# A change to a kernel

A Trainium2 kernel in raw Bass. Each change is traced through the code before it is run; then its result is given, and at the end why.

## The inputs

From the reference program:

~~~python
D_MODEL = 1024
BATCH = 1
SEQ = 512
DEPTH = 1
CTX_LEN = 256
GRID_W = 64
CHUNK = 64
N_DIR = 2
GLA_HEADS = 4
GLA_DK = 64
GLA_DV = 128
GLA_RANK = 16
GLA_TAU = 16.0
GLA_QK = GLA_HEADS * GLA_DK
GLA_V = GLA_HEADS * GLA_DV
GDN_HEADS = 4
GDN_DK = 128
GDN_DV = 128
GDN_QK = GDN_HEADS * GDN_DK
GDN_V = GDN_HEADS * GDN_DV
CONV_K = 3
CONV_CH = 2 * GDN_QK + GDN_V
EPS = 1e-6
SPLIT_SIZES = (GLA_QK, GLA_QK, GLA_V, GLA_V, N_DIR * GLA_RANK,
               GDN_QK, GDN_QK, GDN_V, GDN_V, N_DIR * GDN_HEADS, N_DIR * GDN_HEADS,
               2 * D_MODEL)
D_IN = sum(SPLIT_SIZES)
DEPTH_2 = 2
HEAD_DIM = 64
NSA_HEADS = 4
NSA_KV_HEADS = 1
CMP_LEN = 32
CMP_STRIDE = 16
CMP_HIDDEN = 128
SEL_BLOCK = 64
SEL_TOP = 16
NSA_WINDOW = 512
MLA_HEADS = 4
MLA_Q_RANK = 256
MLA_KV_RANK = 128
MLA_NOPE = 64
MLA_ROPE = 32
MLA_V = 64
ROPE_THETA = 10000.0
SWA_HEADS = 8
SWA_KV_HEADS = 1
SWA_WINDOW = 128
REL_BUCKETS = 32
REL_MAX_DIST = 512
N_BIAS_HEADS = NSA_HEADS + SWA_HEADS
NEG = -1e30
def setup_inputs(seed=0):
    out = dict(first_inputs(seed))
    for name, value in second_inputs(seed + 1).items():
        if name != "x":
            out[name + "_2"] = value
    return out
def setup_inputs(seed=0):
    import zlib
    import numpy as np
    out = dict(_drawn_inputs(seed))
    spreads = {}
    factors = {'c_ctx': 2.693,
     'gla_ub': 5.999,
     'gla_onorm': 4.464,
     'gdn_onorm': 4.427,
     'b_gate': 4.251,
     'mla_q_norm_2': 3.016,
     'swa_sinks_2': 6.147}
    for name, (base, spread) in spreads.items():
        noise = np.random.default_rng([zlib.crc32(name.encode()), seed]).standard_normal(out[name].shape)
        drawn = base * np.exp(spread * noise) if base else spread * noise
        out[name] = __import__('jax').numpy.asarray(drawn.astype(out[name].dtype))
    for name, factor in factors.items():
        out[name] = (out[name] * factor).astype(out[name].dtype)
    return out
~~~

## The kernel

This version passes the check below. Parts that the changes do not touch are left out, as marked.

~~~python
import itertools
import numpy as np
import concourse.bass as bass
from concourse import mybir
F32 = mybir.dt.float32
ACT = mybir.ActivationFunctionType
ALU = mybir.AluOpType
AX = mybir.AxisListType
EPS = 1e-6
NEG = -1e30
AQ, AK, AV, AG, ALR, BQ, BK, BV, BG, BB, MG = 0, 256, 512, 1024, 1536, 1568, 2080, 2592, 3104, 3616, 3632
N_Q, N_KV, N_G, M_CQ, M_CKV, M_KR, S_Q, S_KV, ZC = 0, 256, 640, 652, 908, 1036, 1068, 1580, 1708
C_ID, C_SEL, C_TRI, C_ONES, C_BLK, C_LVL, C_NST, C_INC, C_EYE, C_ROPE, C_OK, C_REV, C_HEAD, C_FOLD, C_BB = 0, 128, 130, 386, 514, 642, 1410, 1538, 1666, 1730, 1858, 1859, 1987, 1991, 2023
C_N = 2039
class Count:
    def __init__(self):
        self.n, self.at, self.final = 0, {}, False
# ... lines 18 to 26 left out
        self.at[name] = self.n
# ... lines 28 to 31 left out
    def __init__(self, eng, sem=None, count=None):
        self.go, self.sem, self.count, self.seen = eng, sem, count, {}
    def wait_ge(self, sem, value):
        if value > self.seen.get(sem, 0):
            self.seen[sem] = value
            self.go.wait_ge(sem, value)
# ... lines 38 to 42 left out
class Banks:
    def __init__(self, banks):
        self.banks, self.k, self.ring, self.of, self.before, self.emptied = banks, 0, list(range(8)), {}, {}, {}
    def begin(self):
        self.k, self.ring, self.now = 0, list(range(8)), {}
    def take(self, t, *name, bank=None):
        b = bank
        if b is None:
            b = self.ring[self.k % len(self.ring)]
            self.k += 1
        if b in self.now:
            for sem, value in self.emptied.get(self.now[b], ()):
                t.wait_ge(sem, value)
        self.now[b] = name
        self.of[name] = b
        return self.banks[b]
    def __getitem__(self, name):
        return self.banks[self.of.get(name, 0)]
    def empty(self, sem, count, *name):
        self.emptied[name] = self.emptied.get(name, ()) + ((sem, count.n),)
def program(nc, I, out):
    nc_allow = nc.allow_non_contiguous_dma(reason="small strided loads")
    nc_allow.__enter__()
    sv, sa, sg, st = (nc.alloc_semaphore(f"{e}_finished") for e in ("vector", "scalar", "gpsimd", "tensor"))
    nv, na, ng, nt = Count(), Count(), Count(), Count()
# ... lines 68 to 78 left out
    TOT = 53184
    AR = nc.alloc_sbuf_tensor("AR", [128, TOT], F32)
# ... lines 81 to 86 left out
    ps = Banks([nc.alloc_psum_tensor(f"P{i}", [128, 512], F32) for i in range(8)])
    def mm(t, o, l, r, s, p):
        return t.matmul(o, l, r, start=s, stop=p, skip_group_check=True)
# ... lines 90 to 99 left out
        for src, t, n in wl[k]:
# ... lines 101 to 105 left out
        return sum(len(src) if isinstance(src, list) else 1 for src, t, n in wl[k])
# ... lines 107 to 112 left out
        for d, (src, t, n) in zip(wviews(k), wl[k]):
# ... lines 114 to 146 left out
    csv = sb(256).rearrange("p (t j) -> p t j", j=32)
    cst = sb(C_N)
    ident = cst[:, C_ID:C_ID + 128]
# ... lines 150 to 179 left out
    for name, _, k in ROWS:
# ... lines 181 to 206 left out
    def setup_s(s):
        s.go.dma_start(cinv[:, :, 0], I["c"][0].rearrange("(p t) -> p t", t=8)).then_inc(s_c, 16)
        s.go.dma_start(cinv[:, :, 1], I["c_ctx"].rearrange("(p t) -> p t", t=8)).then_inc(s_c, 16)
        s.go.dma_start(cst[:, 0:C_TRI], I["consts"][:, 0:C_TRI]).then_inc(s_cst, 16)
# ... lines 211 to 218 left out
        s.go.dma_start(cst[:, C_TRI:], I["consts"][:, C_TRI:]).then_inc(s_cst2, 16)
# ... lines 220 to 224 left out
    def setup_t(t):
# ... lines 226 to 229 left out
        t.go.transpose(p[:, 128:236], stage2[0:108, 0:128], ident[0:108, 0:108]).then_inc(st, nt("vec"))
        t.wait_ge(s_rl, 16)
        p = ps.take(t, "rl")
        t.go.transpose(p[0:32, 0:12], rl[0:12, 0:32], ident[0:12, 0:12]).then_inc(st, nt("rl"))
# ... lines 234 to 277 left out
    def setup_v(v):
        v.do.memset(csv, 0.0).then_inc(sv, nv("csv"))
# ... lines 280 to 292 left out
        v.do.scalar_tensor_tensor(out=bg, in0=vc("bmod", 8, 8), scalar=1.0, in1=vc("norm_g", 0, 8), op0=ALU.add, op1=ALU.mult).then_inc(sv, nv())
# ... lines 294 to 297 left out
        def turned(k):
            v.wait_ge(st, nt["mod", k])
            v.do.tensor_copy(mrow[:, 512 * k:512 * k + 512], ps["mod", k][:, :]).then_inc(sv, nv("mrow", k))
            ps.empty(sv, nv, "mod", k)
            c = slice(4 * (k % 2), 4 * (k % 2) + 4)
            A_, B_ = (x.rearrange("p (j m) -> p j m", j=2)[:, :, c] for x in (modA, modB))
            bm, g_, bg_ = (x.unsqueeze(1).to_broadcast([128, 2, 4]) for x in (vc("bmod", 4 * (k % 2), 4), vc("norm_g", 4 * (k % 2), 4), bg[:, c]))
            v.wait_ge(st, nt["modT", k])
            pmv = ps["modT", k][:, 0:8].rearrange("p (m j) -> p j m", j=2)
            if k < 2:
                v.do.tensor_tensor(B_, pmv, bm, ALU.add).then_inc(sv, nv("modAB", k))
            else:
                v.do.tensor_tensor(A_, pmv, g_, ALU.mult).then_inc(sv, nv())
                v.do.tensor_tensor(A_, A_, bg_, ALU.add).then_inc(sv, nv("modAB", k))
            ps.empty(sv, nv, "modT", k)
# ... lines 313 to 336 left out
    def setup_a(a):
# ... lines 338 to 344 left out
        a.wait_ge(sv, nv["csv"])
        a.do.activation(csv[:, :, 0:2], cinv, ACT.Silu, bias=0.0, scale=1.0).then_inc(sa, na("silu_c"))
        for i in XROWS:
            a.wait_ge(s_x[i], 16)
            a.do.activation(junk, xsv[:, i, :], ACT.Square, bias=0.0, scale=1.0, accum_out=ss[:, i:i + 1]).then_inc(sa, na("squares", i))
        for m in range(1, 8, 2):
            a.wait_ge(st, nt["hT", m])
            a.do.activation(hT[:, m, :], ps["hT", m][:, :], ACT.Copy, bias=0.0, scale=1.0).then_inc(sa, na())
            ps.empty(sa, na, "hT", m)
        for m in range(1, 8, 2):
            a.wait_ge(st, nt["hC", m])
            a.do.activation(hC[:, m, :], ps["hC", m][:, 0:256], ACT.Copy, bias=0.0, scale=1.0).then_inc(sa, na())
# ... lines 357 to 418 left out
    SH = M(2048).rearrange("p (a c n) -> p a c n", a=2, c=8)
    rmf = rm.rearrange("p a n -> p (a n)")
    SP_ = rmf[:, 0:512].rearrange("p (a k n) -> p a k n", a=2, k=2)
# ... lines 422 to 483 left out
        ps.ring = [0, 1, 2, 3]
# ... lines 485 to 497 left out
        ps.ring = list(range(8))
# ... lines 499 to 554 left out
    def gla_v(v):
        meet(v, "setup")
        def keys_of(a):
            for lo, hi in XC:
                v.wait_ge(st, nt["ak", a, lo])
                v.do.tensor_copy(akT[:, a, lo:hi], ps["ak", a, lo][:, 0:hi - lo]).then_inc(sv, nv())
                ps.empty(sv, nv, "ak", a, lo)
# ... lines 562 to 601 left out
        v.do.scalar_tensor_tensor(out=U[:, qs, :], in0=U[:, qs, :], scalar=0.0, in1=E[:, qs, :], op0=ALU.min, op1=ALU.subtract).then_inc(sv, nv())
# ... lines 603 to 662 left out
    def gla_chain_v(v, hp):
# ... lines 664 to 667 left out
        for step in range(11):
            for n in range(2):
                c = step_of(n, step)
                nx = step_of(n, step + 1)
                dst = SH[:, n, nx - 4, :] if step >= 3 else SP_[:, n, step % 2, :]
                p = ps["ds", hp, step, n]
                v.wait_ge(st, nt["ds", hp, step, n])
                if step == 0:
                    v.do.tensor_copy(dst, p[:, 0:128]).then_inc(sv, nv("s", hp))
# ... lines 677 to 691 left out
    def gla_a(a_):
        meet(a_, "setup")
        def query(a):
            a_.wait_ge(st, nt["aq", a])
            a_.do.activation(aqT[:, a, :], ps["aq", a][:, :], ACT.Copy, bias=0.0, scale=0.125).then_inc(sa, na())
            ps.empty(sa, na, "aq", a)
        def value(a):
            a_.wait_ge(st, nt["av", a])
            a_.do.activation(av[:, a, :], ps["av", a][:, :], ACT.Copy, bias=0.0, scale=1.0).then_inc(sa, na("av", a))
# ... lines 701 to 706 left out
        a_.do.activation(E, U, ACT.Abs, bias=0.0, scale=1.0).then_inc(sa, na())
        a_.do.activation(E, E, ACT.Exp, bias=0.0, scale=-1.0).then_inc(sa, na())
        a_.wait_ge(sv, nv["dt"])
        a_.do.activation(u2, u, ACT.Abs, bias=0.0, scale=1.0).then_inc(sa, na())
        a_.do.activation(u2, u2, ACT.Exp, bias=0.0, scale=-1.0).then_inc(sa, na())
        a_.wait_ge(s_tabs, 32)
        a_.do.activation(tabs[:, 0:8], tabs[:, 0:8], ACT.Exp, bias=0.0, scale=1.0).then_inc(sa, na())
        a_.do.activation(E, E, ACT.Ln, bias=one_c, scale=1.0).then_inc(sa, na())
        a_.do.activation(u2, u2, ACT.Ln, bias=one_c, scale=1.0).then_inc(sa, na("softplus"))
# ... lines 716 to 754 left out
    def gla_ends_a(a_, hp, n, exp):
# ... lines 756 to 759 left out
        for a0, a1 in ((0, 4), (4, 6)):
# ... lines 761 to 763 left out
            a_.do.activation(KN[:, n, a0:a1, :], ps["kn", hp, n, a0][:, 0:128 * (a1 - a0)].rearrange("p (a n) -> p a n", n=128),
                             ACT.Copy, bias=0.0, scale=1.0).then_inc(sa, na("kn", hp, n, a0))
            ps.empty(sa, na, "kn", hp, n, a0)
    def gla_out_a(a_, hp):
        for a in range(4):
            a_.wait_ge(st, nt["oa", hp, a])
            a_.do.activation(oA[:, a, 256 * hp:256 * hp + 256], ps["oa", hp, a][:, 0:256], ACT.Copy, bias=0.0, scale=1.0).then_inc(sa, na())
# ... lines 771 to 810 left out
    def gated_a(a, yT, onorm, name):
        for h in range(4):
            a.wait_ge(st, nt["yT", name, h])
            a.do.activation(yT[:, h, :], ps["yT", name, h][:, :], ACT.Copy, bias=0.0, scale=onorm).then_inc(sa, na("y", name))
# ... lines 815 to 850 left out
    def conv_t(t):
        meet(t, "ya")
        w, = wviews(4)
        for m in range(12):
# ... lines 855 to 864 left out
            if m == 9:
                for k in range(len(segs)):
                    t.wait_ge(sg, ng["square", k])
                    w_ = sqs[k].shape[1]
                    p = ps.take(t, "l2", k)
                    mm(t.go, p[:, 0:w_], ones, sqs[k], True, True).then_inc(st, nt("l2", k))
# ... lines 871 to 876 left out
    def conv_a(a):
        meet(a, "ya")
        def from_psum(m):
            b = m % 2
            mid = cvec[:, 48 + m:49 + m]
            for lo, hi in ((256, 768), (0, 256)) if m >= 4 else ((256, 768),):
                p = ps["conv", m, lo]
                a.wait_ge(st, nt["conv", m, lo])
                a.do.activation(CI[:, b, lo:hi], p[:, 0:hi - lo], ACT.Copy, bias=0.0, scale=1.0).then_inc(sa, na())
                a.do.activation(CO[:, b, lo:hi], p[:, 0:hi - lo], ACT.Copy, bias=0.0, scale=mid).then_inc(sa, na("taps", m))
                ps.empty(sa, na, "conv", m, lo)
        from_psum(0)
        for m in range(12):
# ... lines 890 to 894 left out
            if m == 8:
                for k in range(len(segs)):
                    w_ = sqs[k].shape[1]
                    a.wait_ge(st, nt["l2", k])
                    a.do.activation(sqs[k], ps["l2", k][:, 0:w_], ACT.Ln, bias=eps_c, scale=1.0).then_inc(sa, na())
# ... lines 900 to 969 left out
    S = [D(512).rearrange("p (h d) -> p h d", h=4) for n in range(2)]
# ... lines 971 to 1032 left out
    def delta_t(t):
# ... lines 1034 to 1069 left out
        def turn(n, k_):
            t.wait_ge(sg, ng["a", n, k_])
            p = ps.take(t, "aT", n, k_, bank=next(banks[n]))
            for h, c in BLOCKS:
                x = mm(t.go, p[rows(h), blk_of(h, c)], Ad[n][k_ % 2][rows(h), blk_of(h, c)], ident[rows(h), rows(h)], True, True)
            x.then_inc(st, nt("aT", n, k_))
# ... lines 1076 to 1079 left out
        def main(n, k_, a):
# ... lines 1081 to 1112 left out
            for h2 in range(2):
# ... lines 1114 to 1120 left out
                x.then_inc(st, nt("ww" if h2 else "ww0", n, k_))
# ... lines 1122 to 1193 left out
    def delta_v(v):
# ... lines 1195 to 1202 left out
        v.do.scalar_tensor_tensor(out=nbe, in0=eg, scalar=-1.0, in1=be, op0=ALU.mult, op1=ALU.mult).then_inc(sv, nv())
# ... lines 1204 to 1218 left out
        def turn(n, k_):
            v.wait_ge(st, nt["aT", n, k_])
            if k_:
                v.wait_ge(st, nt["xx", n, k_ - 1, 5])
            v.do.tensor_tensor(b4(XX[n][:, 0:256]), b4(ps["aT", n, k_][:, 0:256]), mask4(level[n][0]), ALU.mult).then_inc(sv, nv("xt1", n, k_))
            ps.empty(sv, nv, "aT", n, k_)
# ... lines 1225 to 1250 left out
        def chain(n, k_, a):
# ... lines 1252 to 1255 left out
            for half in range(2):
# ... lines 1257 to 1279 left out
                if i < 11:
                    dst = S[n]
# ... lines 1282 to 1284 left out
                    for h2 in range(2):
                        p = ps["sn", n, i, h2][:, 0:256].rearrange("p (h d) -> p h d", h=2)
                        if i == 0:
                            v.do.tensor_copy(dst[:, h2:4:2, :], p).then_inc(sv, nv("state", n, i))
                        else:
                            v.do.tensor_tensor(dst[:, h2:4:2, :], p, dst[:, h2:4:2, :], ALU.add).then_inc(sv, nv("state", n, i))
# ... lines 1291 to 1319 left out
    def delta_a(a_):
        meet(a_, "conv")
        a_.wait_ge(sv, nv["gam"])
        a_.do.activation(eg, gam, ACT.Exp, bias=0.0, scale=1.0).then_inc(sa, na("eg"))
        a_.wait_ge(sv, nv["ed"])
        a_.do.activation(ed, ed, ACT.Exp, bias=0.0, scale=1.0).then_inc(sa, na("ed"))
        a_.wait_ge(st, nt["gam"])
        a_.wait_ge(sv, nv["be"])
        for c in range(2):
            src = ps["gam",][:, 256 + 48 * c:304 + 48 * c].rearrange("p (a n h) -> p a n h", a=6, n=2)
            for n in range(2):
                a_.do.activation(decd[:, n, :, :, c], src[:, :, n, :], ACT.Exp, bias=0.0, scale=1.0).then_inc(sa, na("dec"))
# ... lines 1332 to 1336 left out
        for a in TILES:
            for name, dst in (("kN", KNd), ("vN", VK)):
                a_.wait_ge(st, nt[name, a])
                a_.do.activation(dst[:, a, :], ps[name, a][:, :], ACT.Copy, bias=0.0, scale=1.0).then_inc(sa, na(name, a))
# ... lines 1341 to 1343 left out
        def main(n, k_, a):
            for k in range(1, 5):
                yield
                a_.wait_ge(st, nt["xx", n, k_, k])
                a_.do.activation(XX[n], ps["xx", n, k_, k][:, :], ACT.Copy, bias=0.0, scale=1.0).then_inc(sa, na("xx", n, k_, k))
# ... lines 1349 to 1357 left out
            a_.do.activation(Ud[n], ps["uu", n, k_][:, :], ACT.Copy, bias=0.0, scale=1.0).then_inc(sa, na("uu", n, k_))
# ... lines 1359 to 1363 left out
            a_.do.activation(WT[n], ps["ww", n, k_][:, :], ACT.Copy, bias=0.0, scale=1.0).then_inc(sa, na("ww", n, k_))
# ... lines 1365 to 1555 left out
    def sums_of_rows(e_, sem, count, X, S3_, p, name):
        a, b, c, d = quarters(X, p)
        s1, s2, s4_ = S3_
        for o, x, y, op in ((s1, c, d, ALU.add), (s2, s1, a, ALU.subtract), (s4_, b, s2, ALU.subtract), (c, a, c, ALU.subtract)):
            e_.do.tensor_tensor(o, x, y, op).then_inc(sem, count(*name, "S", p))
# ... lines 1561 to 1583 left out
    def first_of_seven(a_, o, name, p):
        a_.wait_ge(st, nt[(*name, p, 1)])
        a_.do.activation(o, ps[(*name, p, 1)][:, :], ACT.Copy, bias=0.0, scale=1.0).then_inc(sa, na(*name, p))
# ... lines 1587 to 1603 left out
    two_mark = (Tw.a, Tw.b)
# ... lines 1605 to 1617 left out
    def wo_s(s):
# ... lines 1619 to 1623 left out
        for k in range(13):
            h, first, n, _ = bias_of(k)
# ... lines 1626 to 1630 left out
    def turned_row(t, l, a):
        t.wait_ge(sv, nv["xrow", l, a])
        for i in range(2):
# ... lines 1634 to 1636 left out
            x.then_inc(st, nt("h2", l, a, i))
    def turned_row_a(a_, l, a):
        for i in range(2):
            a_.wait_ge(st, nt["h2", l, a, i])
            a_.do.activation(hT2[:, 4 * i:4 * i + 4, 128 * a:128 * a + 128], ps["h2", l, a, i][:, :].rearrange("p (m n) -> p m n", m=4),
                             ACT.Copy, bias=0.0, scale=1.0).then_inc(sa, na("h2", l, a))
            ps.empty(sa, na, "h2", l, a, i)
# ... lines 1644 to 1696 left out
    def wo_a(a_):
# ... lines 1698 to 1700 left out
        for p in range(2):
            for a in (2 * p, 2 * p + 1):
                a_.wait_ge(sv, nv["x1", a])
                a_.do.activation(tmp, XR[:, a, :], ACT.Square, bias=0.0, scale=1.0, accum_out=s4[:, a:a + 1]).then_inc(sa, na())
# ... lines 1705 to 1709 left out
            if p == 0:
                for k in range(13):
                    n, dst = bias_of(k)[2:]
                    a_.wait_ge(st, nt["bias", k])
                    src = ps["bias", k][:, 0:n]
                    a_.do.activation(dst, src if k < 5 else src.rearrange("p (b j) -> p b j", b=2), ACT.Copy, bias=0.0, scale=1.0).then_inc(sa, na())
# ... lines 1716 to 1727 left out
    def norm_row_a(a_, a, junk_):
        a_.do.activation(junk_, XR[:, a, :], ACT.Square, bias=0.0, scale=1.0, accum_out=nsm[:, a:a + 1]).then_inc(sa, na())
# ... lines 1730 to 1733 left out
        v.do.scalar_tensor_tensor(out=xns[l][:, a, :], in0=XR[:, a, :], scalar=nsm[:, a:a + 1], in1=pre_row[l], op0=ALU.mult, op1=ALU.mult).then_inc(sv, nv("xrow", l, a))
    L = Space(*two_mark, gap_hi)
    sm = L(64)
    pe_st, peT, sinks = L(128), L(32), L(8)
    pst = L(1024)
    qT = L(1024).rearrange("p (a n) -> p a n", a=2)
    KS, KW, SK = L(512), L(512), L(516)
    SKb = SK.rearrange("p (b j) -> p b j", b=4)
    SQ = L(2048).rearrange("p (a n) -> p a n", a=4)
    VN_ = L(816).rearrange("p (a n) -> p a n", a=4)
# ... lines 1744 to 1752 stand in the diff
    rp = L(1024).rearrange("p (k n) -> p k n", k=4)
    SKx = rp[:, 2:4, :].rearrange("p k n -> p (k n)")
    HS, HS4 = [L(32), L(32)], L(128).rearrange("p (h c) -> p h c", h=4)
    RC = [L(512).rearrange("p (t c) -> p t c", t=16) for _ in range(2)]
    HP = [L(128), L(128)]
    MC = xnf[:, 0:1664].rearrange("p (a n) -> p a n", a=4)
# ... lines 1759 to 1767 stand in the diff
    PB_at = PT_at + 1024 * NJT
    xns = [xn, AR[:, PB_at:PB_at + 4096].rearrange("p (a n) -> p a n", a=4)]
    mn, su = (At(2 * NJS).rearrange("p (j e) -> p j e", e=2) for _ in range(2))
# ... lines 1771 to 1782 stand in the diff
    assert L.b <= TOT - 1408
    s_up2 = landing("mla_up")
    s_pe, s_sk, s_pst, s_out = landing("cmp_pos"), landing("sinks"), landing("norm_post"), landing("out")
    def two_s(s, l):
        w0 = W2 + 10 * l
        if l:
            for k in range(w0 + 1, w0 + 3):
                load(s, k)
        meet(s, f"layer{l}")
        s.go.dma_start(pe_st[0:32, :], I["cmp_pos_2"][l].rearrange("k (t s) d -> (k t) (s d)", s=2)).then_inc(s_pe, 16)
# ... lines 1793 to 1798 stand in the diff
        for dst, c in ((uk, 0), (uv, 64)):
            s.go.dma_start(dst.rearrange("p (h c) -> p h c", h=4), wukv[:, :, c:c + 64]).then_inc(s_up2, 16)
        s.go.dma_start(wc2, I["cmp_w2_2"][l].rearrange("k p n -> p k n")).then_inc(s_up2, 16)
        s.go.dma_start(pst, I["norm_post_2"][l:l + 1, :].to_broadcast([128, 1024])).then_inc(s_pst, 16)
        for k in range(w0 + 3, w0 + 10):
            load(s, k)
        if l == 0:
            load(s, w0 + 10)
            s.wait_ge(st, nt["pv", 0, NJ - 1])
# ... lines 1808 to 1813 left out
    def pT(t, p, w, c, m, name):
# ... lines 1815 to 1821 left out
    def two_t(t, l):
# ... lines 1823 to 1825 left out
        def small(a):
            t.wait_ge(sa, na["h2", l, a])
# ... lines 1828 to 1848 left out
        t.go.transpose(p[:, 0:32], pe_st[0:32, :], ident[0:32, 0:32]).then_inc(st, nt("pe", l))
        w, = weights(t, w0 + 2)
        for a in range(2):
            p = ps.take(t, "q", l, a)
            pT(t, p, w, 128 * a, 128, ("q", l, a))
        p = ps.take(t, "ksw", l)
        pT(t, p, w, 256, 128, ("ksw", l))
        p = ps.take(t, "kvc", l)
        pT(t, p, w, 384, 128, ("kvc", l))
        nt.mark("weights", w0 + 2)
        t.wait_ge(sv, nv["mcn", l])
        for k in range(3):
            p = ps.take(t, "ct", l, k)
            for a in range(4):
                x = t.go.transpose(p[:, 128 * a:128 * a + 128], MC[:, a, 128 * k:128 * k + 128], ident)
# ... lines 1864 to 1866 left out
        for a in range(4):
            x = t.go.transpose(p[0:32, 128 * a:128 * a + 128], MC[:, a, 384:416], ident)
        x.then_inc(st, nt("kr", l))
        w, = weights(t, w0 + 3)
        for a in range(4):
            p = ps.take(t, "sq", l, a)
            pT(t, p, w, 128 * a, 128, ("sq", l, a))
# ... lines 1874 to 1925 left out
    def out_gate(t, l, m, i, bank=None):
        k = W2 + 10 * l + 7 - m // 4
        w, = weights(t, k)
        if i == 0:
            ps.take(t, "sz", l, m, bank=bank)
        x = mm(t.go, ps["sz", l, m][:, :], w[:, i, 128 * (m % 4):128 * (m % 4) + 128], hT2[:, i, :], i == 0, i == 7)
        if i == 7:
            x.then_inc(st, nt("sz", l, m))
            if m in (4, 3):
                nt.mark("weights", k)
# ... lines 1936 to 1938 left out
        v.do.scalar_tensor_tensor(out=z, in0=z, scalar=1.0, in1=ps["sz", l, m][:, :], op0=ALU.add, op1=ALU.mult).then_inc(sv, nv())
# ... lines 1940 to 1943 left out
    def two_v(v, l):
# ... lines 1945 to 1968 left out
        v.do.tensor_scalar(sm[:, 8:12], sm[:, 8:12], 0.5, None, ALU.mult).then_inc(sv, nv())
        rsq_v(v, sm[:, 8:16], sm[:, 8:16], 1.0 / 128, "mla", l)
        for a in range(4):
            v.do.tensor_scalar(MC[:, a, 0:256], MC[:, a, 0:256], sm[:, 8 + a:9 + a], None, ALU.mult).then_inc(sv, nv())
            v.do.tensor_scalar(MC[:, a, 256:384], MC[:, a, 256:384], sm[:, 12 + a:13 + a], None, ALU.mult).then_inc(sv, nv("mcn", l))
# ... lines 1974 to 1977 left out
        for dst, r0 in ((KS, 0), (KW, 64)):
            for r1 in (0, 64):
                v.do.tensor_copy(dst[r1:r1 + 64, :], ps["ksw", l][r0:r0 + 64, :]).then_inc(sv, nv())
# ... lines 1981 to 2003 left out
        for kv in range(2):
            v.wait_ge(st, nt["c", l, kv])
            if kv == 0:
                for r1 in (0, 64):
                    v.do.tensor_scalar(KC[r1:r1 + 64, r1 // 2:r1 // 2 + 31], ps["c", l, 0][0:64, 0:31], 0.5, None, ALU.mult).then_inc(sv, nv())
            else:
                v.do.scalar_tensor_tensor(out=VC, in0=ps["c", l, 1][:, 0:64].unsqueeze(1).to_broadcast([128, 4, 64]), scalar=0.5,
# ... lines 2011 to 2031 left out
    def two_a(a_, l):
# ... lines 2033 to 2036 left out
        for a in range(4):
            a_.wait_ge(sv, nv["mc", l, a])
            a_.do.activation(jk, MC[:, a, 0:256], ACT.Square, bias=0.0, scale=1.0, accum_out=sm[:, 8 + a:9 + a]).then_inc(sa, na())
            a_.do.activation(jk[:, 0:128], MC[:, a, 256:384], ACT.Square, bias=0.0, scale=1.0, accum_out=sm[:, 12 + a:13 + a]).then_inc(sa, na())
        na.mark("mcr", l)
        a_.wait_ge(st, nt["sk", l])
        for r, q in ((slice(0, 64), slice(64, 128)), (slice(64, 128), slice(0, 64))):
            a_.do.activation(SKx[r, :], ps["sk", l][q, :], ACT.Copy, bias=0.0, scale=1.0).then_inc(sa, na("sk", l))
        a_.wait_ge(sv, nv["vn2", l])
        a_.do.activation(gt_, VN_[:, :, 128:140], ACT.Tanh, bias=0.0, scale=0.5).then_inc(sa, na("gates", l))
        for a in range(2):
            a_.wait_ge(st, nt["q", l, a])
            a_.do.activation(qT[:, a, :], ps["q", l, a][:, :], ACT.Copy, bias=0.0, scale=-0.125).then_inc(sa, na())
            ps.empty(sa, na, "q", l, a)
        a_.wait_ge(st, nt["kvc", l])
        for kv in range(2):
            r0 = 64 * kv
            a_.do.activation(KC2[kv][0:64, :], ps["kvc", l][r0:r0 + 64, :], ACT.Copy, bias=0.0, scale=1.0).then_inc(sa, na())
            a_.do.activation(KC2[kv][64:128, 0:511], ps["kvc", l][r0:r0 + 64, 1:512], ACT.Copy, bias=0.0, scale=1.0).then_inc(sa, na("kvc", l))
        ps.empty(sa, na, "kvc", l)
        for a in range(4):
            a_.wait_ge(st, nt["sq", l, a])
            a_.do.activation(SQ[:, a, :], ps["sq", l, a][:, :], ACT.Copy, bias=0.0, scale=-0.125).then_inc(sa, na())
# ... lines 2060 to 2064 left out
        a_.do.activation(QR.rearrange("p a h n -> p (a h n)"), ps["qr", l][:, :], ACT.Copy, bias=0.0, scale=-(96 ** -0.5)).then_inc(sa, na("qr", l))
        ps.empty(sa, na, "qr", l)
        for what, dst, scale in (("qn", QM, -(96 ** -0.5)), ("kn", KM, 1.0)):
            for e in range(2):
                a_.wait_ge(st, nt[what, l, e])
                for i in range(2):
                    a_.do.activation(dst[0:64, 2 * e + i, :], ps[what, l, e][64 * i:64 * i + 64, :], ACT.Copy, bias=0.0, scale=scale).then_inc(sa, na())
                ps.empty(sa, na, what, l, e)
        for i in range(2):
            a_.wait_ge(st, nt["vm", l, i])
            a_.do.activation(VM[:, 2 * i:2 * i + 2].rearrange("p a h n -> p (a h n)"), ps["vm", l, i][:, :], ACT.Copy, bias=0.0, scale=1.0).then_inc(sa, na())
# ... lines 2076 to 2078 left out
    def two_g(g, l):
        ng.mark("at", f"layer{l}")
        g.wait_ge(st, nt["h2", l, 3, 1])
        for z in (SKb[:, :, 0:1], KC, HS4, Pc, RC[0][:, :, 31:32], RC[1][:, :, 31:32]):
            g.do.memset(z, 0.0).then_inc(sg, ng("q0", l))
        rsq_g(g, sm[:, 8:16], "mla", l)
        g.wait_ge(sv, nv["peT", l])
        g.wait_ge(sa, na["kvc", l])
        for kv in range(2):
            src = bass.AP(tensor=KC2[kv].tensor, offset=KC2[kv].offset, ap=[list(KC2[kv].ap[0]), [2, 16], [16, 31]])
            g.do.tensor_tensor(RC[kv][:, :, 0:31], src, peT[:, 16 * kv:16 * kv + 16].unsqueeze(2).to_broadcast([128, 16, 31]),
                               ALU.add).then_inc(sg, ng("rc", l, kv))
        ng.mark("at", f"qkv{l}")
        meet(g, f"qkv{l}")
    JOBS = []
    for qb in range(4):
# ... lines 2095 to 2102 stand in the diff
    def gates_in(i):
        x = GATES[PER_JOB * i:PER_JOB * i + PER_JOB]
        return x, [m for m, k in x if k == 7]
    GROUP = ({"slc": 0, "win": 0, "mla": 2}, {"swa": 0})
    def keys_of(qb, kind):
        if kind == "swa":
            return (0, 1, 129, [1]) if qb == 0 else (qb - 1, 2, 257, [0, 129])
        return 0, qb + 1, 128 * qb + 128, [128 * b for b in range(qb + 1)]
# ... lines 2111 to 2113 left out
        return bias_a[:, 4 if kind == "mla" else h, 512 - nk:512]
    def bias_cmp(qb, nc):
        j0 = 415 - 128 * qb
        return bias_a[:, 0:4, j0:j0 + 16 * (nc - 1) + 1:16]
    def place(kind, a):
# ... lines 2119 to 2126 stand in the diff
        meet(t, f"qkv{l}")
        few = itertools.cycle((0, 1)), itertools.cycle((3, 4))
        all_ = itertools.cycle((2, 0, 1)), itertools.cycle((5, 3, 4))
        def score(j):
            qb, kind, a = JOBS[j]
            q = slice(128 * qb, 128 * qb + 128)
            k0, nb, nk, at = keys_of(qb, kind)
            for e in range(2):
                r = slice(64 * e, 64 * e + 64)
                p = ps.take(t, "s", l, j, e, bank=next(rings[0]))
                if kind == "mla":
                    a_, b_ = QM[0:96, 2 * a + e, q], KM[0:96, 2 * a + e, 0:nk]
                elif kind == "swa":
                    c = 129 * k0 + at[0] if qb == 0 else 129 * k0 + 1
                    c = c - 1 if qb == 0 else c
                    a_, b_ = SQ[r, a, q], SK[r, c:c + nk]
                else:
                    a_, b_ = qT[r, a, q], (KS if kind == "slc" else KW)[r, 0:nk]
                mm(t.go, p[:, 0:nk], a_, b_, True, True).then_inc(st, nt("s", l, j, e))
        def score_cmp(qb):
            p = ps.take(t, "scc", l, qb, bank=next(rings[0]))
            for a in range(2):
                x = mm(t.go, p[:, 64 * a:64 * a + 64], qT[:, a, 128 * qb:128 * qb + 128], KC, True, True)
            x.then_inc(st, nt("scc", l, qb))
        def turn(j):
            qb, kind, a = JOBS[j]
# ... lines 2153 to 2162 stand in the diff
            t.go.transpose(p[:, 0:128], Pc.rearrange("p h c -> p (h c)"), ident).then_inc(st, nt("pcT", l, qb))
        def product(j):
            qb, kind, a = JOBS[j]
            k0, nb, nk, at = keys_of(qb, kind)
            k, c = place(kind, a)
# ... lines 2168 to 2174 stand in the diff
                    if kind == "mla":
                        vv = VM[:, k0 + b, 2 * a + e, :]
# ... lines 2177 to 2206 stand in the diff
            for k in range(2):
                t.wait_ge(sv, nv["mixed", l, qb, k])
        def ended(p, i):
            if l == 0 and (p, i) == (1, 3):
                for a in range(2):
                    turned_row(t, 1, a)
        seven_t(t, MXT, SSy, w0 + 8, w0 + 9, ("y2", l), started, ended)
    def out_of_psum(e_, sem, count, write, l, j, e):
        qb, kind, a = JOBS[j]
        w_ = 128 * keys_of(qb, kind)[1]
# ... lines 2217 to 2223 stand in the diff
        def least(j):
            qb, kind, a = JOBS[j]
            k0, nb, nk, at = keys_of(qb, kind)
# ... lines 2227 to 2233 stand in the diff
        def norm(j):
            v.wait_ge(sa, na["p", l, j, 1])
            v.do.reciprocal(su[:, j % NJS, :], su[:, j % NJS, :]).then_inc(sv, nv("r", l, j))
        def least_cmp(qb):
            nc = 8 * qb + 7
# ... lines 2239 to 2242 left out
            v.do.tensor_tensor(Pc[:, :, 0:nc], pv, bias_cmp(qb, nc), ALU.add).then_inc(sv, nv())
            ps.empty(sv, nv, "scc", l, qb)
            v.do.tensor_reduce(mnc, Pc[:, :, 0:nc], AX.X, ALU.min).then_inc(sv, nv("minc", l, qb))
        def norm_cmp(qb):
            v.wait_ge(sa, na["pc", l, qb])
            v.do.tensor_reduce(suc, Pc[:, :, 0:8 * qb + 7], AX.X, ALU.add).then_inc(sv, nv())
            v.do.reciprocal(suc, suc).then_inc(sv, nv())
            v.do.tensor_tensor(suc, suc, gt_[:, qb, 0:12:3], ALU.mult).then_inc(sv, nv("rc2", l, qb))
        def out_cmp(qb):
# ... lines 2252 to 2254 left out
            v.do.tensor_copy(PcT, ps["pcT", l, qb][:, 0:128]).then_inc(sv, nv("pcT", l, qb))
            ps.empty(sv, nv, "pcT", l, qb)
        def gated(qb, k):
            v.wait_ge(st, nt["pv", l, PER * qb + 8 + k])
            if k == 0:
                v.wait_ge(st, nt["pvc", l, qb])
            q = slice(128 * qb, 128 * qb + 128)
# ... lines 2262 to 2278 stand in the diff
                norm_cmp(qb)
            if qb < 4 and at == CMP_TURN:
                out_cmp(qb)
            if 1 <= i < NJ + 1:
                norm(i - 1)
            if i >= PV and ends(i - PV) is not None:
                gated((i - PV) // PER, ends(i - PV))
# ... lines 2286 to 2291 left out
        def scaled(a, j, x):
            v.do.tensor_tensor(CP[a % 2][j], x, pst[:, 512 * j:512 * j + 512], ALU.mult).then_inc(sv, nv())
        def row(a):
            r = sm[:, 16 + a:17 + a]
            v.wait_ge(sa, na["squares", l, a])
            v.do.tensor_scalar(r, sm[:, 2 * a:2 * a + 1], sm[:, 2 * a + 1:2 * a + 2], 4096 * EPS, ALU.add, ALU.add).then_inc(sv, nv("rsq", "y", l, a))
            v.wait_ge(sg, ng["rsq", "y", l, a])
            for j in range(2):
                xv = XR[:, a, 512 * j:512 * j + 512]
                v.do.scalar_tensor_tensor(out=xv, in0=CP[a % 2][j], scalar=r, in1=xv, op0=ALU.mult, op1=ALU.add).then_inc(sv, nv("y", l, a))
        for p in range(2):
            v.wait_ge(sa, na["y2", l, p])
            half(p, 2, Cy[p][0][0], P1y[p], 2 * p, 0)
        v.wait_ge(sg, ng["pst", l])
        for p in range(2):
            u2, u3 = Cy[p][0][1], Cy[p][1][0]
            scaled(2 * p, 0, Cy[p][0][0])
# ... lines 2309 to 2312 left out
            half(p, 5, Cy[p][1][1], u3, 2 * p + 1, 1)
            plus(v, u2, name, p, 5, u2)
            ps.empty(sv, nv, *name, p, 5)
            scaled(2 * p + 1, 1, Cy[p][1][1])
# ... lines 2317 to 2324 left out
    def attn_a(a_, l):
        meet(a_, f"qkv{l}")
        def expo(j):
            qb, kind, a = JOBS[j]
            nk = keys_of(qb, kind)[2]
            for e in range(2):
                P = PB[j % NJP][e][:, 0:nk]
                a_.wait_ge(sv, nv["min", l, j, e])
                if j >= NJS:
                    a_.wait_ge(sg, ng["normed", l, j - NJS, 1])
                a_.do.activation(P, P, ACT.Exp, bias=mn[:, j % NJS, e:e + 1], scale=-1.0, accum_out=su[:, j % NJS, e:e + 1]).then_inc(sa, na("p", l, j, e))
        def expo_cmp(qb):
# ... lines 2337 to 2350 stand in the diff
            if qb < 4 and at == CMP_EXP:
                expo_cmp(qb)
        for p in range(2):
# ... lines 2354 to 2360 stand in the diff
        for p in range(2):
            for a, j in ((2 * p + 1, 1), (2 * p, 1), (2 * p + 1, 0)):
                squares(a, j)
            for a in (2 * p, 2 * p + 1) if l == 0 else ():
# ... lines 2365 to 2370 left out
    def attn_g(g, l):
        w0 = W2 + 10 * l
        def normed(j):
            qb, kind, a = JOBS[j]
            nk = keys_of(qb, kind)[2]
            g.wait_ge(sv, nv["r", l, j])
            for e in range(2):
                P, r = PB[j % NJP][e][:, 0:nk], su[:, j % NJS, e:e + 1]
# ... lines 2379 to 2384 left out
        for i in range(NJ):
            qb, at = divmod(i, PER)
            nc = 8 * qb + 7
            if at == 0:
                g.wait_ge(sv, nv["minc", l, qb])
                g.do.tensor_tensor(Pc[:, :, 0:nc], Pc[:, :, 0:nc], mnc.unsqueeze(2).to_broadcast([128, 4, nc]), ALU.subtract).then_inc(sg, ng("subc", l, qb))
            if at == CMP_SUM + 1:
                g.wait_ge(sv, nv["rc2", l, qb])
                g.do.tensor_tensor(Pc[:, :, 0:nc], Pc[:, :, 0:nc], suc.unsqueeze(2).to_broadcast([128, 4, nc]), ALU.mult).then_inc(sg, ng("pc", l, qb))
# ... lines 2394 to 2403 left out
        for p in range(2):
            for a in (2 * p, 2 * p + 1):
                rsq_g(g, sm[:, 16 + a:17 + a], "y", l, a)
# ... lines 2407 to 2428 left out
    def run(fn, eng, sem, count):
        if count is not None:
            count.n = 0
        if fn is tensor:
            ps.begin()
        fn(Lane(eng, sem, count if count is not None else Count()))
    for fn, sem, count in ((tensor, st, nt), (vector, sv, nv), (scalar, sa, na), (gpsimd, sg, ng), (sync, None, None)):
        run(fn, Dry(), sem, count)
    for count in (nv, na, ng, nt):
        count.final = True
    with nc.Block() as block:
        @block.tensor
        def _(eng):
            run(tensor, eng, st, nt)
        @block.vector
        def _(eng):
            run(vector, eng, sv, nv)
        @block.scalar
        def _(eng):
            run(scalar, eng, sa, na)
        @block.gpsimd
        def _(eng):
            run(gpsimd, eng, sg, ng)
        @block.sync
        def _(eng):
# ... lines 2454 to 2513 left out
~~~

## The check

Each version is built for the chip and then run in the instruction-level simulator with its race detector on. The run must end, and the outputs must be finite and agree with the reference within bounds. A version can fail by a data race, a semaphore race, a deadlock, NaN or inf, wrong values, a read of memory that it has not written, or a refusal by the build. The simulator fills memory that was never written with NaN and refuses most reads of bytes that still belong to an earlier tile. The race detector takes semaphore waits and drains, with what follows from them, as order. Queue order serves between TensorE's matmuls and transposes, except in the row-tile case below; on another engine it does not order a compute instruction's write after an earlier compute instruction's read, whatever the distance. It also counts as data races, when nothing orders them, two engines on one PSUM bank and 32-partition quadrant, reads included; two matmuls from different row tiles of one tiling mode into one bank and quadrant; and two Pool instructions in which different Q7 cores both read or both write the same 16 partitions, the cores being counted from each operand's start partition. A wait on an engine's compute instruction covers its earlier compute instructions. Most reads of SBUF or PSUM bytes last written under another tensor's name are refused, padding included.

## Change 1, to the kernel above

~~~diff
--- before.py
+++ after.py
@@ -1744,9 +1744,10 @@
     VM = L(1024).rearrange("p (a h n) -> p a h n", a=4, h=4)
     QM = L(2048).rearrange("p (h n) -> p h n", h=4)
     KM = L(2048).rearrange("p (h n) -> p h n", h=4)
-    KC, VC = L(64), L(256).rearrange("p (h d) -> p h d", h=4)
+    KC, VC = L(64), cst[:, C_LVL + 256:C_LVL + 512].rearrange("p (h d) -> p h d", h=4)
     gt_ = L(48).rearrange("p (a k) -> p a k", a=4)
-    Pc, PcT = L(128).rearrange("p (h c) -> p h c", h=4), L(128)
+    spare = csv.rearrange("p t j -> p (t j)")
+    Pc, PcT = spare[:, 0:128].rearrange("p (h c) -> p h c", h=4), spare[:, 128:256]
     lm = (L.a, L.b)
     KC2 = [L(512), L(512)]
     QR = L(512).rearrange("p (a h n) -> p a h n", a=4, h=4)
@@ -1759,9 +1760,9 @@
     cqT = xnf[:, 1664:2688].rearrange("p (a n) -> p a n", a=2)
     ckT = xnf[:, 2688:3200]
     At = Space(*lm, gap_hi)
-    NJP, NJT, NJS = 5, 2, 8
+    NJP, NJT, NJS = 5, 3, 8
     PT_at = At.b
-    PT = [[At(512) for _ in range(2)] for _ in range(NJT)]
+    PT = [At(1024).rearrange("p (e n) -> p e n", e=2) for _ in range(NJT)]
     assert At.b == PT_at + 1024 * NJT
     PB = [[At(512) for _ in range(2)] for _ in range(NJP)]
     assert PB[0][0].offset + 512 * 9 == PB[4][1].offset
@@ -1771,12 +1772,12 @@
     mnc, suc = At(4), At(4)
     MJ, pre_row[1] = AR[:, PT_at:PT_at + 1024], AR[:, PT_at + 1024:PT_at + 2048]
     SZ = MXT = AR[:, keep0 + 4096:keep0 + 8192].rearrange("p (m n) -> p m n", m=8)
-    y_at = [two_mark[1] + 512 * k for k in range(21)]
+    y_at = [two_mark[1] + 512 * k for k in range(19)]
     SSy = [[AR[:, y_at[3 * p + k]:y_at[3 * p + k] + 512].rearrange("p (k n) -> p k n", k=4) for k in range(3)] for p in range(2)]
     P1y = [AR[:, y_at[6 + p]:y_at[6 + p] + 512] for p in range(2)]
     Cy = [[[AR[:, y_at[8 + 4 * p + 2 * r + j]:y_at[8 + 4 * p + 2 * r + j] + 512] for j in range(2)] for r in range(2)] for p in range(2)]
-    CP = [[AR[:, y_at[16 + 2 * r + j]:y_at[16 + 2 * r + j] + 512] for j in range(2)] for r in range(2)]
-    assert qT.offset == y_at[0] and y_at[20] <= KC2[0].offset
+    CP = [[AR[:, b + 512 * j:b + 512 * j + 512] for j in range(2)] for b in (y_at[16], PT_at + 2048)]
+    assert qT.offset == y_at[0] and y_at[18] <= KC2[0].offset
     up2 = AR[:, TOT - 1408:TOT]
     uq, uq_rope = up2[:, 0:512].rearrange("p (k n) -> p k n", k=2), up2[:, 512:768].rearrange("p (k n) -> p k n", k=2)
     uk, uv, wc2 = up2[:, 768:1024], up2[:, 1024:1280], up2[:, 1280:1408].rearrange("p (k n) -> p k n", k=2)
@@ -1793,6 +1794,7 @@
         s.go.dma_start(sinks, I["swa_sinks_2"][l:l + 1, :].to_broadcast([128, 8])).then_inc(s_sk, 16)
         wuq = I["mla_w_uq_2"][l].rearrange("(k p) (h c) -> k p h c", p=128, h=4)
         wukv = I["mla_w_ukv_2"][l].rearrange("p (h c) -> p h c", h=4)
+        s.wait_ge(st, nt["h2", l, 3, 1])
         for k in range(2):
             s.go.dma_start(uq[:, k, :].rearrange("p (h c) -> p h c", h=4), wuq[k, :, :, 0:64]).then_inc(s_up2, 16)
             s.go.dma_start(uq_rope[:, k, :].rearrange("p (h c) -> p h c", h=4), wuq[k, :, :, 64:96]).then_inc(s_up2, 16)
@@ -2095,8 +2097,8 @@
         JOBS += [(qb, *x) for x in (("slc", 0), ("win", 0), ("swa", 0), ("slc", 1), ("win", 1), ("swa", 1),
                                     ("mla", 0), ("swa", 2), ("mla", 1), ("swa", 3))]
     NJ, PER = len(JOBS), 10
-    TURN, PV = 3, 4
-    CMP_EXP, CMP_SUM, CMP_TURN, CMP_PV = 1, 2, 5, (6, 8)
+    TURN, PV = 4, 6
+    CMP_EXP, CMP_SUM, CMP_TURN, CMP_PV = 1, 2, 5, {1: 0, 4: 1}
     GATES = [(m, i) for m in (5, 4, 0, 1, 2, 3) for i in range(8)]
     PER_JOB = 4
     FILLED = len(GATES) // PER_JOB
@@ -2119,8 +2121,12 @@
         k = 0 if kind != "swa" else 1
         c = 128 * (GROUP[k][kind] + a)
         return k, slice(c, c + 128)
+    def narrow(j):
+        return keys_of(JOBS[j][0], JOBS[j][1])[1] <= 2
+    def halves(j):
+        return ("both",) if narrow(j) else (0, 1)
     def by_vector(j, e):
-        return e == 0 or j % 4 == 1
+        return j % 2 == 0 if e == "both" else e == 0
     def ends(j):
         return {8: 0, 9: 1}.get(j % PER)
     def attn_t(t, l):
@@ -2153,10 +2159,15 @@
             k0, nb, nk, at = keys_of(qb, kind)
             for e in range(2):
                 t.wait_ge(sg, ng["normed", l, j, e])
-                p = ps.take(t, "pT", l, j, e, bank=next(rings[1]))
+                if e == 0 or not narrow(j):
+                    p = ps.take(t, "pT", l, j, "both" if narrow(j) else e, bank=next(rings[1]))
+                c = 256 * e if narrow(j) else 0
                 for b in range(nb):
-                    x = t.go.transpose(p[:, 128 * b:128 * b + 128], PB[j % NJP][e][:, at[b]:at[b] + 128], ident)
-                x.then_inc(st, nt("pT", l, j, e))
+                    x = t.go.transpose(p[:, c + 128 * b:c + 128 * b + 128], PB[j % NJP][e][:, at[b]:at[b] + 128], ident)
+                if e in halves(j):
+                    x.then_inc(st, nt("pT", l, j, e))
+            if narrow(j):
+                x.then_inc(st, nt("pT", l, j, "both"))
         def turn_cmp(qb):
             t.wait_ge(sg, ng["pc", l, qb])
             p = ps.take(t, "pcT", l, qb, bank=next(rings[1]))
@@ -2168,7 +2179,7 @@
             if kind == ("slc", "swa")[k] and a == 0:
                 ps.take(t, "o", l, qb, k, bank=6 + k)
             o = ps["o", l, qb, k]
-            for e in range(2):
+            for e in halves(j):
                 t.wait_ge(sv, nv["pT", l, j, e]) if by_vector(j, e) else t.wait_ge(sa, na["pT", l, j, e])
             for b in range(nb):
                 for e in range(2):
@@ -2177,30 +2188,40 @@
                     else:
                         v0 = {"slc": 0, "win": 64, "swa": 140}[kind]
                         vv = VN_[:, k0 + b, v0:v0 + 64]
-                    x = mm(t.go, o[64 * e:64 * e + 64, c], vv, PT[j % NJT][e][:, 128 * b:128 * b + 128],
+                    x = mm(t.go, o[64 * e:64 * e + 64, c], vv, PT[j % NJT][:, e, 128 * b:128 * b + 128],
                            b == 0 and kind != "win", b == nb - 1)
             x.then_inc(st, nt("pv", l, j))
         def product_cmp(qb, a):
             t.wait_ge(sv, nv["pcT", l, qb])
             o = ps["o", l, qb, 0]
             mm(t.go, o[:, 128 * a:128 * a + 128], VC[:, 2 * a:2 * a + 2, :].rearrange("p h d -> p (h d)"), PcT, False, True).then_inc(st, nt("pvc", l, qb))
+        def turned(i):
+            qb, at = divmod(i, PER)
+            if TURN <= i < NJ + TURN:
+                turn(i - TURN)
+            if qb < 4 and at == CMP_TURN:
+                turn_cmp(qb)
+        def scored(i):
+            qb, at = divmod(i, PER)
+            if i < NJ:
+                score(i)
+            if qb < 4 and at == 0:
+                score_cmp(qb)
+        def summed(i):
+            if PV <= i < NJ + PV:
+                product(i - PV)
+                qb, at = divmod(i - PV, PER)
+                if at in CMP_PV:
+                    product_cmp(qb, CMP_PV[at])
+        def filled(i):
+            for m, k in gates_in(i)[0]:
+                out_gate(t, l, m, k, bank=(2, 5)[m % 2])
         for i in range(NJ + PV):
             rings = few if i <= FILLED else all_
-            if TURN <= i < NJ + TURN:
-                turn(i - TURN)
-            for m, k in gates_in(i)[0]:
-                out_gate(t, l, m, k, bank=(2, 5)[m % 2])
-            if i < NJ:
-                score(i)
-            qb, at = divmod(i, PER)
-            if qb < 4 and at == 0:
-                score_cmp(qb)
-            if qb < 4 and at == CMP_TURN:
-                turn_cmp(qb)
-            if PV <= i < NJ + PV:
-                product(i - PV)
-            if qb < 4 and at in CMP_PV:
-                product_cmp(qb, CMP_PV.index(at))
+            if i % 2 == 0:
+                turned(i), filled(i), scored(i), summed(i)
+            else:
+                summed(i), scored(i), filled(i), turned(i)
         w0 = W2 + 10 * l
         def started(p, i):
             qb = 3 if p else 0
@@ -2217,7 +2238,12 @@
         e_.wait_ge(st, nt["pT", l, j, e])
         if j >= NJT:
             e_.wait_ge(st, nt["pv", l, j - NJT])
-        write(PT[j % NJT][e][:, 0:w_], ps["pT", l, j, e][:, 0:w_]).then_inc(sem, count("pT", l, j, e))
+        p = ps["pT", l, j, e]
+        if e == "both":
+            src, dst = p.rearrange("p (e n) -> p e n", e=2)[:, :, 0:w_], PT[j % NJT][:, :, 0:w_]
+        else:
+            src, dst = p[:, 0:w_], PT[j % NJT][:, e, 0:w_]
+        write(dst, src).then_inc(sem, count("pT", l, j, e))
         ps.empty(sem, count, "pT", l, j, e)
     def attn_v(v, l):
         meet(v, f"qkv{l}")
@@ -2227,7 +2253,7 @@
             for e in range(2):
                 v.wait_ge(st, nt["s", l, j, e])
                 if j >= NJP:
-                    v.wait_ge(st, nt["pT", l, j - NJP, e])
+                    v.wait_ge(st, nt["pT", l, j - NJP, "both" if narrow(j - NJP) else e])
                 v.do.tensor_tensor_reduce(PB[j % NJP][e][:, 0:nk], ps["s", l, j, e][:, 0:nk], bias_for(qb, kind, 2 * a + e, nk), 1.0, 3e38,
                                           ALU.add, ALU.min, mn[:, j % NJS, e:e + 1]).then_inc(sv, nv("min", l, j, e))
                 ps.empty(sv, nv, "s", l, j, e)
@@ -2262,17 +2288,21 @@
             v.do.tensor_tensor(MXT[:, 4 * k:4 * k + 4, q], ps["o", l, qb, k][:, :].rearrange("p (a n) -> p a n", a=4),
                                SZ[:, 4 * k:4 * k + 4, q], ALU.mult).then_inc(sv, nv("mixed", l, qb, k))
             ps.empty(sv, nv, "o", l, qb, k)
+        def turned(i):
+            for e in halves(i - TURN) if TURN <= i < NJ + TURN else ():
+                if by_vector(i - TURN, e):
+                    out_of_psum(v, sv, nv, v.do.tensor_copy, l, i - TURN, e)
         out_gate_v(v, l, 6)
         for i in range(NJ + PV):
             for m in gates_in(i - 1)[1] if i else ():
                 out_gate_v(v, l, m)
-            if i >= TURN and i < NJ + TURN:
-                for e in range(2):
-                    if by_vector(i - TURN, e):
-                        out_of_psum(v, sv, nv, v.do.tensor_copy, l, i - TURN, e)
+            if i % 2 == 0:
+                turned(i)
             qb, at = divmod(i, PER)
             if i < NJ:
                 least(i)
+            if i % 2:
+                turned(i)
             if qb < 4 and at == 0:
                 least_cmp(qb)
             if qb < 4 and at == CMP_SUM:
@@ -2337,14 +2367,18 @@
             P = Pc[:, :, 0:8 * qb + 7]
             a_.wait_ge(sg, ng["subc", l, qb])
             a_.do.activation(P, P, ACT.Exp, bias=0.0, scale=-1.0).then_inc(sa, na("pc", l, qb))
+        def turned(i):
+            for e in halves(i - TURN) if TURN <= i < NJ + TURN else ():
+                if not by_vector(i - TURN, e):
+                    out_of_psum(a_, sa, na, lambda o, x: a_.do.activation(o, x, ACT.Copy, bias=0.0, scale=1.0), l, i - TURN, e)
         out_gate_a(a_, l, 6)
         for i in range(NJ + PV):
-            if i >= TURN and i < NJ + TURN:
-                for e in range(2):
-                    if not by_vector(i - TURN, e):
-                        out_of_psum(a_, sa, na, lambda o, x: a_.do.activation(o, x, ACT.Copy, bias=0.0, scale=1.0), l, i - TURN, e)
+            if i % 2 == 0:
+                turned(i)
             if i < NJ:
                 expo(i)
+            if i % 2:
+                turned(i)
             for m in gates_in(i)[1]:
                 out_gate_a(a_, l, m)
             qb, at = divmod(i, PER)
@@ -2354,7 +2388,7 @@
             first_of_seven(a_, P1y[p], ("y2", l), p)
         def squares(a, j):
             a_.wait_ge(sv, nv["half", l, a, j])
-            a_.do.activation(PT[0][0], Cy[a // 2][a % 2][j], ACT.Square, bias=0.0, scale=1.0, accum_out=sm[:, 2 * a + j:2 * a + j + 1]).then_inc(sa, na())
+            a_.do.activation(PT[0][:, 0, :], Cy[a // 2][a % 2][j], ACT.Square, bias=0.0, scale=1.0, accum_out=sm[:, 2 * a + j:2 * a + j + 1]).then_inc(sa, na())
             na.mark("squares", l, a)
         for p in range(2):
             squares(2 * p, 0)
~~~

### Trace

1. Hunks in order.
 - `VC` moves to `cst` columns 898:1154. `Pc`/`PcT` move onto the 256 columns of `csv`. `lm` starts earlier.
 - `NJT` 2→3, and each `PT` slot becomes one [128,2,512] view.
 - `y_at` has 19 entries. `CP[1]` moves to `PT_at+2048`.
 - `two_s` gains a wait on `h2(l,3,1)` before the `up2` loads.
 - `TURN, PV` 3,4→4,6. `CMP_PV` is now keyed by the job's place.
 - `narrow`/`halves`/`by_vector` select engines and names.
 - `turn` packs narrow jobs into one bank at columns 0 and 256. `product` follows the new names.
 - The tensor loop alternates its order by parity of `i`. `out_of_psum`, the PB wait, the vector and scalar loops and the `squares` junk follow.

2. New homes. `C_LVL`=642 and the next constant is 1410, so 898:1154 lies wholly in the level masks. The printed readers are the delta stage's `mask4(level[n][0])`, which is over before `two_v`. `VC` is written in full on 128 partitions before `product_cmp`. For layer 1 the write sits behind `v.wait_ge(st, nt["c", l, kv])`, later on TensorE than layer 0's reads.
 `csv` is 256 wide and `spare[:,0:128]` plus `[:,128:256]` fit. Its printed use is setup. `two_g` memsets all of `Pc` after `g.wait_ge(st, nt["h2", l, 3, 1])`, which covers every earlier TensorE reader. `PcT` is copied whole before use. The definitions of `sb` and other possible readers are left out.

3. Space, in columns from `y_at[0]`: qT 1024, KW 512, SK 516, SQ 2048, VN_ 816, VM 1024, QM+KM 4096 = 10036 = `lm`'s second part (KS, KC and gt_ lie below `gap_hi`). `y_at[18]`=9216 ≤ 10036, so the assert holds. `L` ends at 10036+3968=14004, below its former end.
 `At`: 3072+5120=8192, ending at 18228; formerly 10420+7168=17588. Growth is 640 columns (2.5 KiB). `gap_hi` is left out, so the total cannot be formed. The new sync wait suggests that this tail may now lie under `up2`.

4. If it does, is `up2` safe? In one layer the `uq`, `uk`, `uv`, `wc2` matmuls belong to `two_t`. Their results are drained before the attention functions pass `meet(..., f"qkv{l}")`, whose body is left out. For layer 1 the DMA follows `s.wait_ge(st, nt["h2", l, 3, 1])`. That transpose waits on `xrow(1,3)`, which follows `y2` and hence all products of layer 0 with their PB, `mn` and `su` accesses.
 Could the new wait hang sync? For l=1, `load(s, k)` for w0+1 and w0+2 precedes it, and layer 0 issued w0+10 and its own last weights. Layer 0's early loads are in left-out lines. The printed order shows no load that `h2` needs placed after the wait.

5. `CP[1]` at `PT_at+2048` is `PT[2]`, beside `MJ` (0:1024) and `pre_row[1]` (1024:2048), and `xns[1]` starts at 3072: no overlap. The last product on `PT[2]` is j=38. `scaled` on an odd row runs after `y2`, which TensorE issues later. Layer 1's HS4 memset (offsets 2560:2688 of `lm`) waits for `h2(1,3,1)`, behind `row(3)`. `SKx` (2048:2560) waits for `sk`, later on TensorE. `CP[0]`=8192:9216 covers part of KM, whose scores are over.

6. Packing. A narrow job has nb ≤ 2, so e=0 uses columns 0:256 and e=1 uses 256:512 of one 512-column bank. `if e in halves(j)` is false for integers against `("both",)`, and one increment follows the last transpose. For nb=1 the copy reads 0:128 and 256:384, both written. The PSUM page of the Trainium skill says that matmuls complete in issue order, so that increment covers e=0 too.
 `ps.empty(..., "pT", l, j, e)` with e="both" matches the name given to `take`. Wide jobs keep two names.
 Is `p.rearrange` legal on what `__getitem__` returns? It returns `self.banks[...]` unsliced, while other printed uses slice first. The handle class is not printed; reshaping a tensor directly is an ordinary form, so this remains a small risk.

7. Engine agreement. For j=0 narrow: `by_vector` true, so vector copies and product waits on `sv`. For j=1 narrow: scalar copies and product waits on `sa`. For j=20 (qb 2, slc, nb=3): e=0 vector, e=1 scalar. All three callers use the same functions. A ScalarE or VectorE copy of a [128,2,w] PSUM operand into SBUF in F32 is legal.

8. Slots. PB: `least(5)` at i=5 waits for pT of job 0, issued at i=4. PT: the copy of job 3 at i=7 waits `pv(0)`, issued at i=6. Last: the copy of 39 at i=43 waits `pv(36)`, at i=42. The last trip, i=45, does product 39 and `gated(3,1)`. `mn` index j%8: before `least(j)` the vector engine has waited `p(j-8,1)` in `norm`.

9. Cycles? At even i=4, TensorE does turn(0), filled, score(4), sum. Vector does the gate of m=4, the copy of job 0, then `least(4)`. Turn(0) needs `normed(0)`, from r at vector i=1. Filled takes bank 2 for m=0, needing m=4 emptied at the head of vector's i=4; scalar's part was at i=3. No later step is needed.
 At odd i=5, TensorE does score(5), turn(1), then turn_cmp. Vector does `least(5)`, skips job 1 and reaches `out_cmp`. Scalar does `expo(5)`, then copies job 1: the order matches. At i=15, turn(11) is narrow, again one take before turn_cmp. At i=25, turn(21) takes two of three banks and turn_cmp the third, whose previous occupant was emptied by i=24.
 At i=13 the rings switch: bank 2's last gate m=2 was emptied at vector i=10 and bank 5's m=3 at i=12.

10. Accumulation in bank 6. Start flags clear a bank's bits in the quadrants written, so order matters. `product_cmp(qb,0)` comes after win0 (place 1) and before slc1 starts (place 3). `product_cmp(qb,1)` comes after win1 (place 4) and before mla0 starts (place 6). It runs at i=10qb+7 and 10qb+10, after `pcT` at 10qb+5. So neither partial sum is lost.
 `PcT` is rewritten at 10qb+15 after waiting `pcT(qb+1)`, issued behind both reads (the exact wait is in left-out lines). `gated(qb,0)` at 10qb+14 waits the second `pvc`, and bank 6 is retaken at 10qb+16. The final `product_cmp(3,1)` falls at i=40, inside the 46 trips.

11. Bank conflicts. Each `take` waits for the emptier of the bank's last name, including both readers' distinct banks for wide jobs. Scores from row tiles 0 and 64 land in successive ring banks, and a bank returns only after vector has emptied it, so the row-tile case is ordered.

12. Weighing: no fault is met on the printed lines. The riskiest access is the layer-1 `up2` DMA beneath the grown `At` tail, closed by `s.wait_ge(st, nt["h2", l, 3, 1])`. What remains uncertain is the unseen `gap_hi`, unseen users of `csv` and the level masks, and the unsliced `rearrange`. The forecast is a pass.

Verdict before the run: it passes the check (chance of passing: 80 in 100).

### Result

The version passed the check. It also gave the right result on a Trainium2 chip.

## Why change 1 passed

A near version failed with a data race:

~~~text
RaceCondition: Single-core race (core 0)
WRITE(AR) without proper synchronization with prior op READ(AR) which is PE instruction #4088, but this WRITE is only synchronized with PE instructions through #4057. The current op is SDMA packets on HWDGE queue of SP (qSPDynamicHW) engines 0,1,2,3,4,5,6,7,8,9,10,11,12,13,14,15 (#101 on engine 0).
Prior Instruction I-4926 :  PE Matmult out=[dt.float32@P4_set+256:[[512, 128], [1, 128]]] in=[dt.float32@AR_set+12544:[[53184, 128], [1, 128]], dt.float32@AR_set+51703:[[53184, 128], [1, 128]]] start_tensor_calc=True stop_tensor_calc=True is_transpose=True tile_size=(128, 128) tile_position=(0, 0) 
[cut]
~~~

From that version to this one:

~~~diff
--- before.py
+++ after.py
@@ -1795,4 +1795,5 @@
         wuq = I["mla_w_uq_2"][l].rearrange("(k p) (h c) -> k p h c", p=128, h=4)
         wukv = I["mla_w_ukv_2"][l].rearrange("p (h c) -> p h c", h=4)
+        s.wait_ge(st, nt["h2", l, 3, 1])
         for k in range(2):
             s.go.dma_start(uq[:, k, :].rearrange("p (h c) -> p h c", h=4), wuq[k, :, :, 0:64]).then_inc(s_up2, 16)
~~~

The easiest place to break is `up2 = AR[:, TOT-1408:TOT]`, columns 51776 to 53184. `two_s` refills it by DMA for each layer while other views of `AR` reach into it.

The near version lacks only `s.wait_ge(st, nt["h2", l, 3, 1])`. Its message names a DMA write from SP racing PE instruction #4088, with PE ordered only through #4057. That transpose reads 128 columns at 12544 and at 51703. `cst`, 2039 wide, would overrun `TOT` from 51703, so 12544 is likely `ident` and 51703 the data. Columns 51703 to 51831 enter `up2`, and so `uq`, by 55.

The reader is likely `turned_row` on `xns[1]`, which starts at `PB_at`. Output column 256 is a bank's third transpose. Of these, only a=3, m=6 keeps `PB`, which takes 5120 columns from `PB_at`, below `TOT`; it gives `PB_at` = 47863 and an end of `xns[1]` at 51959. Before the change `PB_at` was 640 lower: `lm` fell by 384 while `PT` grew by 1024. `xns[1]` then ended at 51319, clear of `up2`.

The wait names the last transpose of the last row, so every earlier TensorE read is finished before `uq` is written. The rule is the checker's and agrees with the DMA page of the Trainium skill: the issuing sequencer waits before dispatch.

The trace in hindsight. The forecast was right. Step 4 decided it, by testing the `up2` refill and quoting the added wait. It argued mainly from layer 0's "PB, `mn` and `su` accesses" and did not name the likely reader, the row transposes of `xns[1]`; the same wait covers them.

Step 3 left the overlap open because `gap_hi` is not printed. The message settles that a read reaches `up2`; the exact base stays likely.

The pass settles the unsliced `rearrange` of step 6 and the accumulation order of step 10, and shows no fault from other users of `csv` or the level masks in step 2. Steps 2, 3, 4 and 10 rested partly on left-out lines.

To carry over. When added slots push later views of one arena upward, recompute where each aliased view ends against regions refilled by DMA. Then check that the issuing queue waits for the last reader of those views.
